# A change to a kernel

A Trainium2 kernel in raw Bass for eight cores. Each change is traced through the code before it is run; then its result is given, and at the end why.

## The inputs

From the reference program:

~~~python
D_MODEL = 1024
BATCH = 8
SEQ = 2048
DEPTH = 1
DEC_BATCH = 128
DEC_SEQ = 8
PAST_LEN = 16384
MIX_W = D_MODEL
LRU_W = MIX_W // 2
LRU_HEADS = 8
LRU_HD = LRU_W // LRU_HEADS
LRU_C = 8.0
CONV_W = 4
POOL_W = MIX_W - LRU_W
POOL_WINDOWS = (2, 4, 8, 16)
POOL_GROUPS = len(POOL_WINDOWS)
POOL_GW = POOL_W // POOL_GROUPS
POOL_BUF = max(POOL_WINDOWS) - 1
D_FF = ((8 * D_MODEL // 3 + 127) // 128) * 128
FFN_CONV_W = 3
EPS = 1e-6
def setup_inputs(seed: int = 0) -> dict:
    key = jax.random.key(seed)
    ks = iter(jax.random.split(key, 40))
    f32 = jnp.float32
    def nrm(shape, s):
        return jax.random.normal(next(ks), shape, f32) * s
    L = DEPTH
    a0 = jax.random.uniform(next(ks), (L, LRU_W), f32, 0.9, 0.999)
    s = a0 ** (1.0 / LRU_C)
    lam = jnp.log(s) - jnp.log1p(-s)
    return {
        "x_prompt": nrm((BATCH, SEQ, D_MODEL), 1.0),
        "x_sample": nrm((DEC_BATCH, DEC_SEQ, D_MODEL), 1.0),
        "c_prompt": nrm((BATCH, D_MODEL), 1.0),
        "c_sample": nrm((DEC_BATCH, D_MODEL), 1.0),
        "state_conv": nrm((L, DEC_BATCH, CONV_W - 1, LRU_W), 1.0),
        "state_lru": nrm((L, DEC_BATCH, LRU_W), 0.5),
        "state_pool": nrm((L, DEC_BATCH, POOL_BUF, POOL_W), 1.0),
        "state_ffn_conv": nrm((L, DEC_BATCH, FFN_CONV_W - 1, 2 * D_FF), 1.0),
        "w_ada": nrm((L, D_MODEL, 6 * D_MODEL), D_MODEL ** -0.5),
        "b_ada": nrm((L, 6 * D_MODEL), 0.01),
        "g_pre1": 1.0 + nrm((L, D_MODEL), 0.1),
        "w_in": nrm((L, D_MODEL, 2 * LRU_W + POOL_W), D_MODEL ** -0.5),
        "w_conv": nrm((L, CONV_W, LRU_W), CONV_W ** -0.5),
        "b_conv": nrm((L, LRU_W), 0.01),
        "w_a": nrm((L, LRU_HEADS, LRU_HD, LRU_HD), LRU_HD ** -0.5),
        "b_a": nrm((L, LRU_W), 0.01),
        "w_i": nrm((L, LRU_HEADS, LRU_HD, LRU_HD), LRU_HD ** -0.5),
        "b_i": nrm((L, LRU_W), 0.01),
        "lam": lam,
        "w_pool": nrm((L, POOL_GROUPS, POOL_GW, POOL_GW), POOL_GW ** -0.5),
        "pool_scale": 1.0 + nrm((L, POOL_W), 0.1),
        "w_out": nrm((L, LRU_W + POOL_W, D_MODEL), (LRU_W + POOL_W) ** -0.5),
        "g_post1": 1.0 + nrm((L, D_MODEL), 0.1),
        "g_pre2": 1.0 + nrm((L, D_MODEL), 0.1),
        "w_up": nrm((L, D_MODEL, 2 * D_FF), D_MODEL ** -0.5),
        "w_fconv": nrm((L, FFN_CONV_W, 2 * D_FF), FFN_CONV_W ** -0.5),
        "b_fconv": nrm((L, 2 * D_FF), 0.01),
        "w_down": nrm((L, D_FF, D_MODEL), D_FF ** -0.5),
        "g_post2": 1.0 + nrm((L, D_MODEL), 0.1),
    }
~~~

## The kernel

This version passes the check below. Parts that the changes do not touch are left out, as marked.

~~~python
import numpy as np
from contextlib import ExitStack
import concourse.bass as bass
import concourse.mybir as mybir
from concourse.bass_utils import run_bass_kernel_spmd
F32 = mybir.dt.float32
BF16 = mybir.dt.bfloat16
AF = mybir.ActivationFunctionType
ALU = mybir.AluOpType
NCORES = 8
D = 1024
SEQ = 2048
DFF = 2816
NJ = 22
TM = 512
NPT = SEQ // TM
NT = NPT + 1
NS = 17
# ... lines 19 to 21 left out
HS = 2 + SEQ
HB = HS + 160
HC = HB + 17
NU = NJ * NT
EPS = 1e-6
# ... lines 27 to 29 left out
SC, SL, SP_, PC, PL, PP, NSM = 0, 192, 256, 1216, 1228, 1232, 1292
# ... lines 31 to 41 left out
class Step:
    def __init__(self, sem):
        self.sem = sem
        self.n = 0
    def inc(self, ins):
        ins.then_inc(self.sem, 1)
        self.n += 1
        return self.n
# ... lines 50 to 57 left out
def build_nc():
    nc = bass.Bass("TRN2", target_bir_lowering=False)
    def din(name, shape, dt=F32):
        return nc.dram_tensor(name, list(shape), dt, kind="ExternalInput").ap()
    def dout(name, shape, dt=F32):
        return nc.dram_tensor(name, list(shape), dt, kind="ExternalOutput").ap()
# ... lines 64 to 79 left out
    yp = dout("yp", [SEQ, D])
    ys = dout("ys", [128, D])
# ... lines 82 to 85 left out
    with ExitStack() as st:
        def at(name, off, shape, dt=F32):
            return nc.alloc_sbuf_tensor_at("sb_" + name, list(shape), dt, offset=BASE + off)
        def sem(name):
            return st.enter_context(nc.semaphore(name))
# ... lines 91 to 99 left out
        w_in_sb = at("w_in_sb", 43584, [128, 12, 8, 128], BF16)
# ... lines 101 to 103 left out
        SC1 = at("SC1", 87616, [128, 1024])
        SC2 = at("SC2", 91712, [128, 1024])
        G1 = at("G1", 95808, [128, 1024])
        hb = at("hb", 99904, [128, 4, 1024], BF16)
# ... lines 108 to 111 left out
        bF = at("bF", 136768, [128, 12, 17])
# ... lines 113 to 121 left out
        xr = at("xr", 188256, [128, 2, 1024])
        xn = at("xn", 196448, [128, 2, 1024])
        rt = at("rt", 204640, [128, 2, 1024])
        stage = at("stage", 7936, [128, 2, 8, 1024], BF16)
        bada = at("bada", 40960, [12, 512])
        silu = at("silu", 2080, [128, 8, 17], BF16)
        sel = at("sel", 2368, [12, 12, 17])
        onerow = at("onerow", 3200, [17, 128])
# ... lines 130 to 135 stand in the diff
        acc = at("acc", 157248, [128, 3, 2, 512])
        stF = at("stF", 169536, [128, 2, NJ, 17, 2])
        NWA = 18
        wdA = at("wdA", 175520, [128, NWA, 1024], BF16)
        wdB = at("wdB", 149056, [128, NJ - NWA, 1024], BF16)
        G2 = at("G2", 16384, [128, 2, 1024])
        x1l = at("x1l", 24576, [128, 4, 1024])
        rt2 = at("rt2", 157248, [128, 2, 1024])
        ps = st.enter_context(nc.psum_tensor("ps", [128, 8, 512], F32))
        d_vecs, d_cst, d_bada, d_sel, d_stm, d_stf = [sem("d_" + n) for n in ("vecs", "cst", "bada", "sel", "stm", "stf")]
        d_gb = [sem("d_gb%d" % i) for i in range(2)]
        d_ada = [sem("d_ada%d" % i) for i in range(2)]
        d_win = [sem("d_win%d" % i) for i in range(2)]
        d_wg, d_wpool, d_wout = sem("d_wg"), sem("d_wpool"), sem("d_wout")
        d_xn = [sem("d_xn%d" % i) for i in range(2)]
        d_x0 = [sem("d_x0%d" % i) for i in range(2)]
        d_xr = [sem("d_xr%d" % i) for i in range(2)]
        d_x1 = [sem("d_x1%d" % i) for i in range(2)]
        d_ms = [sem("d_ms%d" % i) for i in range(2)]
        d_mS1, d_mG, d_mS2 = sem("d_mS1"), sem("d_mG"), sem("d_mS2")
        d_wu = [sem("d_wu%d" % i) for i in range(4)]
# ... lines 157 to 162 stand in the diff
            sem("a_" + n) for n in ("ch", "silu", "bc", "be", "dv", "id", "P", "xc", "gg", "th", "a", "em", "rW", "r2", "r1", "T", "Z", "acc", "gelu", "rF")]
        v_ch, v_init, v_oh, v_dv, v_ada, v_bin, v_sb, v_n1, v_xc, v_pz, v_bt, v_hr, v_mix, v_rw, v_x1, v_n2, v_hw, v_hs, v_c, v_FS, v_F = [
            sem("v_" + n) for n in ("ch", "init", "oh", "dv", "ada", "bin", "sb", "n1", "xc", "pz", "bt", "hr", "mix", "rw", "x1", "n2", "hw", "hs", "c", "FS", "F")]
        g_hc, g_hp, g_tc, g_tp, g_xcb, g_a2, g_hs, g_ms, g_f = [
            sem("g_" + n) for n in ("hc", "hp", "tc", "tp", "xcb", "a2", "hs", "ms", "f")]
        def v_conv(q, k):
            return vecs[:, V_CONV + q * 6 + k: V_CONV + q * 6 + k + 1]
        def v_ffn(h, j, k):
            o = V_FFN + (h * NJ + j) * 4 + k
# ... lines 172 to 176 left out
        def stat(base, i, n=1):
            return stats[:, base + i:base + i + n]
        S_N1, S_W, S_N2, S_F = 0, 17, 34, 51
# ... lines 180 to 195 left out
        def bank2(lo):
            return ps[:, lo:lo + 2, :].rearrange("p a b -> p (a b)")
        def x_rows(k, i):
            if k == 0 and i >= 2:
                return x0b[:, i - 2, :], d_x0[i - 2], 16
            return xn[:, i % 2, :], d_xn[i % 2], 16 * (2 * k + i // 2 if k else 1)
        def turn_bank(n):
            return ps[:, n % 2, :].bitcast(BF16)
        def w_bank(k, i):
            return 6 if k == NPT else (0, 6, 2, 4)[i]
        PARTS = (1, 0, 2, 4, 3, 5)
# ... lines 207 to 215 stand in the diff
            j, r = divmod(n, NT)
            return (j, r) if j == 0 else (j, NPT if r == 0 else r - 1)
        def mixed(j):
            return NPT if j == 0 else NT * j
# ... lines 220 to 223 left out
        def u_ps(n, h, shift):
            b = ps[:, 2 * (n % 4) + h, :]
# ... lines 226 to 233 left out
        def u_pair(n):
            r = 2 * (n % 4)
            return ps[:, r:r + 2, 0:170].rearrange("p h (s w) -> p h s w", w=10)
        def u_of(i):
            return NT * (NJ - 1) + 1 + min(NPT - 1, ((i + 1) * 128 - 1) // STEP)
        def d_bank(i):
            return 2 * ((NU + i) % 4)
        def pe_prog(pe):
            need = Need(pe)
            def ada(pi):
                lo = ada_bank(pi)
# ... lines 245 to 254 stand in the diff
                    need(v_ada, 5)
                if pi in (1, 4):
                    for c in range(8):
                        for k in range(8):
                            ins = pe.matmul(ps[:, lo, c * 17:(c + 1) * 17], lhsT=stage[:, pi % 2, k, c * 128:(c + 1) * 128], rhs=silu[:, k, :],
                                            start=(k == 0), stop=(k == 7))
                    ins.then_inc(p_ada, 1)
                    return
                need(d_bada, 16)
                need(d_sel, 16)
                for half in range(2):
                    pe.matmul(ps[0:17, lo + half, :], lhsT=sel[:, 2 * PARTS[pi] + half, :], rhs=bada[:, :], start=True, stop=False)
                    for k in range(8):
                        ins = pe.matmul(ps[0:17, lo + half, :], lhsT=silu[:, k, :], rhs=stage[:, pi % 2, k, half * 512:(half + 1) * 512],
                                        start=False, stop=(k == 7))
                ins.then_inc(p_ada, 1)
# ... lines 271 to 286 stand in the diff
            def P(k, g):
                N = seqs(k)[0]
                need(d_win[1], 16)
                need(a_gg, 4 * k + 3 + g // 2)
                for kk in range(8):
                    ins = pe.matmul(ps[:, 2 + g, 0:N], lhsT=w_in_sb[:, 8 + g, kk, :], rhs=hT[:, kk, 0:N], start=(kk == 0), stop=(kk == 7))
                ins.then_inc(p_P, 1)
            def Q(k, q):
                N = seqs(k)[0]
                need(d_win[0], 16)
# ... lines 297 to 303 stand in the diff
                    need(a_gg, 4 * k + q - 1)
                for half, sg in ((0, p_X), (1, p_B)):
                    for kk in range(8):
                        ins = pe.matmul(ps[:, 2 + 2 * (q % 2) + half, 0:N], lhsT=w_in_sb[:, 4 * half + q, kk, :], rhs=hT[:, kk, 0:N],
                                        start=(kk == 0), stop=(kk == 7))
                    ins.then_inc(sg, 1)
            def gates(k, q):
# ... lines 311 to 319 stand in the diff
                ins.then_inc(p_Gt, 1)
            def Z(k, g):
# ... lines 322 to 329 stand in the diff
                need(a_Z, 4 * k + g - 1)
                pe.matmul(ps[:, 6 + g % 2, 0:N], lhsT=wpool_sb[:, g, :], rhs=pzin[:, g, 0:N], start=True, stop=True).then_inc(p_Z, 1)
            def W(k, i):
                lo = w_bank(k, i)
                need(d_wout, 16)
                need(a_Z, 4 * k + 4)
                need(v_mix, 4 * k + 4)
                if lo == 0:
                    need(a_T, last_turn(k))
                    need(v_ada, 6)
                elif lo == 6:
                    need(a_th, 4 * min(k + 1, NT - 1) + 4)
                else:
                    need(a_P, 4 * min(k + 1, NT - 1) + 4)
                for half in range(2):
                    for kk in range(8):
                        ins = pe.matmul(ps[:, lo + half, :], lhsT=mixT[:, kk, i * 128:(i + 1) * 128], rhs=w_out_sb[:, kk, half * 512:(half + 1) * 512],
                                        start=(kk == 0), stop=(kk == 7))
                ins.then_inc(p_W, 1)
            def T(key):
                kind, k, i = key
                n = TURN[key]
                need(a_id, 1)
                if kind == 1:
                    pe.wait_ge(v_n1, sub(k, i) + 1)
# ... lines 355 to 369 stand in the diff
                for c in range(8):
                    ins = pe.transpose(out=tb[:, c * 128:(c + 1) * 128], in_=hb[:, slot, c * 128:(c + 1) * 128], identity=identb[:])
                ins.then_inc(p_T, 1)
            def shift_up():
                need(d_wu[0], 16)
                need(g_ms, 1)
                need(v_rw, sub(NPT - 1, 3) + 1)
                need(a_P, 4 * NT)
                for h in range(2):
                    for kk in range(8):
                        ins = pe.matmul(ps[:, 4 + h, 0:17], lhsT=wu[:, 0, kk, h, :], rhs=h2T[:, kk, HB:HC], start=(kk == 0), stop=(kk == 7))
                ins.then_inc(p_be, 1)
            def U(n):
# ... lines 383 to 386 left out
                need(a_T, TURN[2, i, 3] if i < NPT else len(TURN))
                if n == 0:
                    need(a_T, TURN[2, NPT - 1, 3])
                if n == 1:
                    need(v_rw, sub(NPT - 1, 3) + 1)
                    need(a_P, 4 * NT)
                if n == 2:
                    need(a_be, 3)
                if n == 3:
                    need(v_rw, NS)
                for h in range(2):
# ... lines 398 to 400 left out
                    for kk in range(8):
                        ins = pe.matmul(ps[:, 2 * (n % 4) + h, 0:N], lhsT=wu[:, j % 4, kk, h, :], rhs=h2T[:, kk, c0:c0 + N], start=(kk == 0), stop=(kk == 7))
                    ins.then_inc(p_U, 1)
            def Dn(i):
                r = d_bank(i)
                need(d_wdA, 16)
                need(g_f, u_of(i) + 1)
# ... lines 408 to 413 stand in the diff
                    wd = wdA[:, j, :] if j < NWA else wdB[:, j - NWA, :]
                    for half in range(2):
                        ins = pe.matmul(ps[:, r + half, :], lhsT=fT[:, j, i * 128:(i + 1) * 128], rhs=wd[:, half * 512:(half + 1) * 512],
                                        start=(j == 0), stop=(j == NJ - 1))
# ... lines 418 to 434 stand in the diff
                    gates(k, 2)
                    P(k, 0)
                    P(k, 1)
                    gates(k, 3)
                    P(k, 2)
# ... lines 440 to 448 stand in the diff
                    if has(k - 1, i):
                        W(k - 1, i)
                if k < NT:
# ... lines 452 to 455 left out
                    for g in range(4):
                        Z(k, g)
# ... lines 458 to 463 stand in the diff
                U(n)
            T((2, NPT, 0))
            for n in range(4, NU):
                U(n)
            for i in range(NS):
                Dn(i)
        def act_prog(act):
            need = Need(act)
            ch = Step(a_ch)
            def rstd(base, i, n, c, done):
                act.wait_ge(a_ch, c)
                c = ch.inc(act.activation(out=stat(base, i, n), in_=stat(base, i, n), func=AF.Ln, scale=1.0 / D, bias=EPS))
                act.wait_ge(a_ch, c)
                act.activation(out=stat(base, i, n), in_=stat(base, i, n), func=AF.Exp, scale=-0.5).then_inc(done, 1)
            def norm1(k, i0):
# ... lines 479 to 481 left out
                for i in range(i0, i0 + n):
                    rows, done, cnt = x_rows(k, i)
                    need(a_ch, ch.n)
# ... lines 485 to 503 left out
            def evT(key):
                kind, k, i = key
# ... lines 506 to 509 left out
                src = turn_bank(n).rearrange("p (c t) -> p c t", c=8)
# ... lines 511 to 517 left out
                else:
                    need(g_ms, 1)
                    dst = h2T[:, :, HS:HB].rearrange("p c (s w) -> p c s w", w=10)
                    for c in range(8):
                        ins = act.copy(out=dst[:, c, :, 2:10], in_=src[:, c, :].rearrange("p (s w) -> p s w", w=8))
                    ins.then_inc(a_T, 1)
            def spread(pi, dst):
                act.wait_ge(p_bc, WIDE[pi] + 1)
                act.copy(out=dst[:], in_=bank2(wide_bank(pi))).then_inc(a_bc, 1)
# ... lines 527 to 538 left out
            def evQ(k, q):
# ... lines 540 to 552 left out
                act.activation(out=xc[:, q, 0:N], in_=ps[:, b, 0:N], func=AF.Identity, scale=v_conv(q, 3),
                               bias=dvec[:, 24 + q:25 + q] if k < NPT else v_conv(q, 4)).then_inc(a_xc, 1)
# ... lines 555 to 557 left out
                act.activation(out=gg[:, q, 0:N], in_=ps[:, b + 1, 0:N], func=AF.Gelu_apprx_tanh,
                               bias=bF[:, 4 + q, 0:1] if k < NPT else 0.0).then_inc(a_gg, 1)
            def tanh(k, q):
                N = seqs(k)[0]
# ... lines 562 to 566 left out
            def decay(k, q):
                if not has(k):
                    return
                N = seqs(k)[0]
                act.wait_ge(a_th, 4 * k + q + 1)
                act.activation(out=thr[:, q, 0:N], in_=thr[:, q, 0:N], func=AF.Exp, scale=hcl(q), bias=hcl(q)).then_inc(a_a, 1)
            def mult(k, p):
                if not has(k):
                    return
                N = seqs(k)[0]
# ... lines 577 to 581 left out
            def evZ(k, g):
                N = seqs(k)[0]
# ... lines 584 to 596 left out
            def shifted_bias(j):
# ... lines 598 to 605 left out
                act.copy(out=shup[:], in_=ps[:, r:r + 2, o:o + 17]).then_inc(a_be, 1)
                for h in range(2):
                    src = ps[:, r + h, o:o + 1]
                    act.activation(out=beff[:, j % 2, h:h + 1], in_=src, func=AF.Identity, scale=wsum[:, h, j:j + 1], bias=v_ffn(h, j, 3)).then_inc(a_be, 1)
            def conv0(n):
# ... lines 611 to 613 left out
                for h in range(2):
                    act.wait_ge(p_U, 2 * n + h + 1)
                    need(g_f, n - 2)
                    need(v_hr, 4 * NT)
                    if i == NPT:
                        need(v_hw, j + 1)
                        bias = v_ffn(h, j, 3)
                    else:
                        need(a_be, 3 * j + 3)
                        bias = beff[:, j % 2, h:h + 1]
                    act.activation(out=u_acc(n, h), in_=u_ps(n, h, 0), func=AF.Identity, scale=v_ffn(h, j, 2), bias=bias).then_inc(a_acc, 1)
# ... lines 625 to 627 left out
            def resF(i):
                act.wait_ge(p_D, i + 1)
                need(v_F, i - 1)
                if i == 0:
                    need(g_f, NU)
                c = ch.inc(act.activation(out=rt2[:, i % 2, :], in_=bank2(d_bank(i)), func=AF.Square, accum_out=stat(S_F, i)))
                rstd(S_F, i, 1, c, a_rF)
            act.dma_start(out=bada[:], in_=bada_d).then_inc(d_bada, 16)
            act.dma_start(out=sel[:].rearrange("p a b -> p (a b)"), in_=sel_d).then_inc(d_sel, 16)
            act.dma_start(out=xr[0:17, 0, :], in_=gvec_d[0:1, :].to_broadcast([17, D])).then_inc(d_gb[0], 16)
# ... lines 638 to 643 stand in the diff
            spread(0, SC1)
            for i in range(4):
                evT((1, 0, i))
            setup2()
            for k in range(NT):
# ... lines 649 to 663 left out
                decay(k, 2)
                decay(k, 3)
                sqW(k - 1, 1)
# ... lines 667 to 675 stand in the diff
                norm2(k - 1, 1)
                sqW(k - 1, 2)
                norm1(k + 1, 2)
# ... lines 679 to 683 left out
                norm2(k - 1, 2)
                norm2(k - 1, 3)
                evT((1, k + 1, 2))
# ... lines 687 to 692 stand in the diff
            conv0(1)
            norm2(NPT, 0)
            gelu(0)
# ... lines 696 to 698 left out
            gelu(2)
            evT((2, NPT, 0))
            for n in range(4, NU):
# ... lines 702 to 709 stand in the diff
            def setup():
                c = ch.inc(v.memset(onerow[:], 0.0))
                v.wait_ge(v_ch, c)
                v.memset(onerow[0:1, :], 1.0).then_inc(v_oh, 1)
            def setup2():
                v.wait_ge(d_vecs, 16)
                taps = vecs[:, V_FFN:V_FFN + 176].rearrange("p (h j k) -> p h j k", h=2, k=4)
                c = ch.inc(v.tensor_tensor(out=wsum[:], in0=taps[:, :, :, 0], in1=taps[:, :, :, 1], op=ALU.add))
                v.wait_ge(v_ch, c)
                v.tensor_tensor(out=wsum[:], in0=wsum[:], in1=taps[:, :, :, 2], op=ALU.add)
                v.tensor_scalar(out=dv4[:, 0, :], in0=vg3[:, :, 0], scalar1=0.5, scalar2=None, op0=ALU.mult)
                v.tensor_scalar(out=dv4[:, 1, :], in0=vg3[:, :, 1], scalar1=0.5, scalar2=None, op0=ALU.mult).then_inc(v_dv, 1)
                v.wait_ge(a_dv, 1)
                v.tensor_scalar(out=dv4[:, 3, :], in0=dvec[:, 20:24], scalar1=-4.0, scalar2=None, op0=ALU.mult).then_inc(v_dv, 1)
# ... lines 724 to 731 stand in the diff
                        need(p_bc, r - 1)
                    out = rt[0:17, r % 2, :]
                    need(d_gb[r % 2], 16 * (1 + r // 2))
                    if pi in (0, 3):
                        v.scalar_tensor_tensor(out=out, in0=src, scalar=1.0, in1=xr[0:17, r % 2, :], op0=ALU.add, op1=ALU.mult).then_inc(v_ada, 1)
                    else:
                        v.tensor_tensor(out=out, in0=src, in1=xr[0:17, r % 2, :], op=ALU.mult).then_inc(v_ada, 1)
                    return
                need(d_vecs, 16)
                src = ps[:, lo, 0:136].rearrange("p (c s) -> p c s", c=8)
                o = V_BADA + (0 if pi == 1 else 8)
                bias = vecs[:, o:o + 8].unsqueeze(2).to_broadcast([128, 8, 17])
                v.tensor_tensor(out=shT[:] if pi == 1 else sh2T[:], in0=src, in1=bias, op=ALU.add).then_inc(v_ada, 1)
# ... lines 745 to 751 stand in the diff
                taps = vecs[:, V_CONV:V_CONV + 24].rearrange("p (q k) -> p q k", k=6)
                c = ch.inc(v.tensor_tensor(out=dvec[:, 24:28], in0=bF[:, 0:4, 0], in1=taps[:, :, 3], op=ALU.mult))
                v.wait_ge(v_ch, c)
                v.tensor_tensor(out=dvec[:, 24:28], in0=dvec[:, 24:28], in1=taps[:, :, 4], op=ALU.add).then_inc(v_bin, 1)
            def seq_bias(c, bank, done, cnt):
                v.wait_ge(done, cnt)
                p3 = v3(ps[:, bank, 0:128], NPT)
                v.tensor_tensor(out=p3, in0=p3, in1=bF[:, c, 1:17].unsqueeze(2).to_broadcast([128, 16, 8]), op=ALU.add).then_inc(v_sb, 1)
            def n1(k, i):
# ... lines 761 to 765 left out
                else:
                    need(a_bc, 1)
                if sub(k, i) >= 2:
                    need(p_T, TURN[(1, k, i - 2) if i >= 2 else (1, k - 1, i + 2)])
                v.scalar_tensor_tensor(out=hb[:, i % 2, :], in0=x_rows(k, i)[0], scalar=stat(S_N1, sub(k, i)), in1=SC1[:], op0=ALU.mult, op1=ALU.mult).then_inc(v_n1, 1)
            def pool_adds(k, g):
# ... lines 772 to 775 left out
                v.wait_ge(a_P, 4 * k + g + 1)
# ... lines 777 to 780 left out
                lo = 16 - w
                for l in range(1, g + 2):
                    sh = 2 ** (l - 1)
                    lo = lo + sh
# ... lines 785 to 789 left out
                ins = v.scalar_tensor_tensor(out=v3(pzin[:, g, 0:N], k), in0=cur[:, :, 15:15 + TS], scalar=1.0 / w, in1=e3[:, :, 15:15 + TS],
# ... lines 791 to 811 left out
            def btA(k, q):
                if not has(k):
                    return
                N = seqs(k)[0]
# ... lines 816 to 818 left out
            def btB(k, q):
# ... lines 820 to 824 left out
                if k < NPT:
                    v.tensor_tensor(out=thi[:, q, 0:N], in0=thi[:, q, 0:N], in1=mbuf[:, q, 0:N], op=ALU.mult).then_inc(v_bt, 1)
# ... lines 827 to 835 left out
            def scan(k, q):
                if not has(k):
                    return
                N = seqs(k)[0]
# ... lines 840 to 842 left out
                v.tensor_tensor_scan(out=xc[:, q, 0:N], data0=thr[:, q, 0:N], data1=thi[:, q, 0:N], initial=init, op0=ALU.mult, op1=ALU.add).then_inc(v_hr, 1)
            def mix(k, q):
                if not has(k):
                    return
                N = seqs(k)[0]
# ... lines 848 to 850 left out
                v.tensor_tensor(out=mixT[:, q, 0:N], in0=xc[:, q, 0:N], in1=gg[:, q, 0:N], op=ALU.mult).then_inc(v_mix, 1)
            def resid(k, i):
# ... lines 853 to 856 left out
                need(*((d_mG, 16) if k == NPT else (a_bc, 2)))
                if s >= 2:
                    need(v_x1, s - 1)
# ... lines 860 to 866 stand in the diff
            def n2(k, i):
                if not has(k, i):
                    return
                s = sub(k, i)
                v.wait_ge(a_r2, s + 1)
                need(v_x1, s + 1)
# ... lines 873 to 879 stand in the diff
                need(d_stf, 16)
                need(a_be, 3 * j + 3)
                c = ch.inc(v.tensor_tensor(out=u_pair(n), in0=u_pair(n), in1=shup[:].unsqueeze(3).to_broadcast([128, 2, 17, 10]), op=ALU.add))
# ... lines 883 to 888 left out
            def taps(n):
                j = u_ji(n)[0]
                c = [0, 0]
                for h in range(2):
                    v.wait_ge(a_acc, 2 * n + h + 1)
                    a = u_acc(n, h)
                    c[h] = ch.inc(v.scalar_tensor_tensor(out=a, in0=u_ps(n, h, 1), scalar=v_ffn(h, j, 1), in1=a, op0=ALU.mult, op1=ALU.add))
                for h in range(2):
                    v.wait_ge(v_ch, c[h])
                    a = u_acc(n, h)
                    v.scalar_tensor_tensor(out=a, in0=u_ps(n, h, 2), scalar=v_ffn(h, j, 0), in1=a, op0=ALU.mult, op1=ALU.add).then_inc(v_c, 1)
# ... lines 900 to 905 left out
            def resF(i):
                v.wait_ge(a_rF, i + 1)
                need(d_G2, 32)
                v.scalar_tensor_tensor(out=rt2[:, i % 2, :], in0=bank2(d_bank(i)), scalar=stat(S_F, i), in1=G2[:, i // 16, :], op0=ALU.mult, op1=ALU.mult).then_inc(v_FS, 1)
# ... lines 910 to 922 stand in the diff
            for k in range(NT):
                for q in range(4):
                    if k == NPT:
# ... lines 926 to 941 stand in the diff
                for q in range(4):
                    btA(k, q)
# ... lines 944 to 955 left out
                scan(k, 3)
                resid(k - 1, 2)
# ... lines 958 to 976 stand in the diff
                need(p_ada, pi - 1)
                g.dma_start(out=stage[:, pi % 2], in_=w_ada[PARTS[pi]].rearrange("k p n -> p k n")).then_inc(d_ada[pi % 2], 16)
            def halo_p(k, c):
                need(v_init, 1)
                need(v_pz, 4 * k + c - 1)
                if k < NPT:
                    need(g_tp, 4 * (k - 1) + c + 1)
                    src = stM[:, PP + c * 15: PP + (c + 1) * 15].rearrange("p (s r) -> p s r", s=1)
                else:
                    need(d_stm, 16)
                    need(g_tp, 4 * k + c - 1)
                    src = stM[:, SP_ + c * 240: SP_ + (c + 1) * 240].rearrange("p (s r) -> p s r", r=15)
                g.tensor_copy(out=pool3(k, c)[:, :, 0:15], in_=src).then_inc(g_hp, 1)
            def tail_p(k, c):
                TS = seqs(k)[2]
                g.wait_ge(a_P, 4 * k + c + 1)
                g.wait_ge(g_hp, 4 * k + c + 1)
                if k < NPT:
                    dst = stM[:, PP + c * 15: PP + (c + 1) * 15].rearrange("p (s r) -> p s r", s=1)
                else:
                    dst = stM[:, SP_ + c * 240: SP_ + (c + 1) * 240].rearrange("p (s r) -> p s r", r=15)
                g.tensor_copy(out=dst, in_=pool3(k, c)[:, :, TS:TS + 15]).then_inc(g_tp, 1)
            def halo_c(k, q):
                need(v_init, 1)
                need(v_xc, 4 * k + q - 1)
                if k < NPT:
                    need(g_tc, 4 * (k - 1) + q + 1)
                    src = stM[:, PC + q * 3: PC + q * 3 + 3].rearrange("p (s r) -> p s r", s=1)
                else:
                    need(d_stm, 16)
                    src = stM[:, SC + q * 48: SC + (q + 1) * 48].rearrange("p (s r) -> p s r", r=3)
                g.tensor_copy(out=conv3(k, q)[:, :, 0:3], in_=src).then_inc(g_hc, 1)
            def tail_c(k, q):
                TS = seqs(k)[2]
                g.wait_ge(a_xc, 4 * k + q + 1)
                g.wait_ge(g_hc, 4 * k + q + 1)
                if k < NPT:
                    dst = stM[:, PC + q * 3: PC + q * 3 + 3].rearrange("p (s r) -> p s r", s=1)
                else:
                    dst = stM[:, SC + q * 48: SC + (q + 1) * 48].rearrange("p (s r) -> p s r", r=3)
                g.tensor_copy(out=dst, in_=conv3(k, q)[:, :, TS:TS + 3]).then_inc(g_tc, 1)
            def xcast(k, q):
                N = seqs(k)[0]
# ... lines 1020 to 1022 left out
            def decay2(k, q):
                if not has(k):
                    return
                N = seqs(k)[0]
                g.wait_ge(a_a, 4 * k + q + 1)
                need(v_bt, 4 * (k - 1) + q + 1)
                g.tensor_tensor(out=mbuf[:, q, 0:N], in0=thr[:, q, 0:N], in1=thr[:, q, 0:N], op=ALU.mult).then_inc(g_a2, 1)
# ... lines 1030 to 1038 left out
            def load_u(j):
                if j < 2:
                    need(p_P, 4 * NT)
                elif j < 4:
                    need(v_hr, 4 * NT)
                else:
                    need(p_U, 2 * NT * (j - 3))
                g.dma_start(out=wu[:, j % 4].rearrange("p k h c -> p (k h c)"), in_=w_up[j]).then_inc(d_wu[j % 4], 16)
            def f(n):
                j, i = u_ji(n)
                c0, N = (STEP * i, STEP) if i < NPT else (STEP * NPT, NMIX)
                g.wait_ge(a_gelu, n + 1)
# ... lines 1051 to 1065 stand in the diff
                    g.wait_ge(v_ada, 5)
                    g.memset(h2T[:, :, HS:HB], 0.0)
                    for r in range(2):
                        g.tensor_scalar(out=h2T[:, :, r], in0=sh2T[:, :, 0], scalar1=-1.0, scalar2=None, op0=ALU.mult)
# ... lines 1070 to 1105 left out
            g.dma_start(out=wdA[:].rearrange("p j n -> p (j n)"), in_=w_down[:, 0:NWA * 1024]).then_inc(d_wdA, 16)
# ... lines 1107 to 1113 left out
        def sp_prog(sp):
# ... lines 1115 to 1121 left out
            def load_xr(k, i):
# ... lines 1123 to 1129 left out
                sp.dma_start(out=xr[:, i % 2, :], in_=src_x(k, i)).then_inc(d_xr[i % 2], 16)
            def spill(k, i):
                if not has(k, i):
                    return
                sp.wait_ge(v_x1, sub(k, i) + 1)
                sp.dma_start(out=x1scr[sub(k, i)], in_=xr[:, i % 2, :]).then_inc(d_x1[i % 2], 16)
            def sample_rows(dst, r, done):
                sp.dma_start(out=dst, in_=modscr[r, 1:17, :].unsqueeze(1).to_broadcast([16, 8, D])).then_inc(done, 16)
            def save_mod(pi):
                r = ROWS[pi]
                sp.wait_ge(v_ada, pi + 1)
                sp.dma_start(out=modscr[r], in_=rt[0:17, r % 2, :]).then_inc(d_ms[r % 2], 16)
            def load_g(gi, slot):
                sp.dma_start(out=xr[0:17, slot, :], in_=gvec_d[gi:gi + 1, :].to_broadcast([17, D])).then_inc(d_gb[slot], 16)
            sp.dma_start(out=cst[:], in_=cst_d).then_inc(d_cst, 16)
            sp.dma_start(out=vecs[:], in_=vecs_d).then_inc(d_vecs, 16)
            load_xn(0, 0)
            sp.dma_start(out=x0b[:, 0, :], in_=src_x(0, 2)).then_inc(d_x0[0], 16)
# ... lines 1148 to 1159 left out
            for k in range(1, NT + 1):
                if k == NPT - 1:
                    sp.wait_ge(p_ada, 6)
                    sp.wait_ge(p_bc, 3)
                    sp.wait_ge(p_bin, 2)
                    sp.wait_ge(g_ms, 1)
                    sp.dma_start(out=stM[:, 0:PC], in_=stm_in).then_inc(d_stm, 16)
                    sp.wait_ge(v_n1, 4 * NPT)
# ... lines 1168 to 1178 stand in the diff
                spill(k - 1, 1)
                load_xn(k + 1, 2)
                load_xn(k + 1, 3)
# ... lines 1182 to 1187 left out
            sp.wait_ge(v_bt, 4 * NT)
            sp.wait_ge(p_Gt, 4 * NT)
            sp.wait_ge(g_tc, 4 * NT)
            sp.dma_start(out=stF[:].rearrange("p h j s r -> p (h j s r)"), in_=stf_in).then_inc(d_stf, 16)
            sp.wait_ge(g_hs, 4 * NT)
            sp.wait_ge(g_tp, 4 * NT)
            sp.dma_start(out=st_out[:, 0:NSM], in_=stM[:]).then_inc(d_so, 16)
            sp.wait_ge(p_U, 2 * NU)
            sp.dma_start(out=G2[:, 0, :], in_=modscr[3, 0:1, :].to_broadcast([128, D])).then_inc(d_G2, 16)
            sample_rows(G2[:, 1, :], 3, d_G2)
            def load_x1(i):
                if i >= 4:
                    sp.wait_ge(d_y[i % 4], 16 * (i // 4))
# ... lines 1201 to 1203 left out
                sp.dma_start(out=x1l[:, i % 4, :], in_=x1scr[i]).then_inc(d_xl[i % 4], 16)
            for i in range(4):
                load_x1(i)
            sp.wait_ge(v_hs, NJ)
# ... lines 1208 to 1215 stand in the diff
            for i in range(4):
                sp.wait_ge(d_y[i], 16 * len(range(i, NS, 4)))
        with nc.Block() as block:
# ... lines 1219 to 1324 left out
~~~

## The check

Each version is built for the chip and then run in the instruction-level simulator with its race detector on. The run must end, and the outputs must be finite and agree with the reference within bounds. A version can fail by a data race, a semaphore race, a deadlock, NaN or inf, wrong values, a read of memory that it has not written, or a refusal by the build. The simulator fills memory that was never written with NaN and refuses most reads of bytes that still belong to an earlier tile. The race detector takes semaphore waits and drains, with what follows from them, as order. Queue order serves between TensorE's matmuls and transposes, except in the row-tile case below; on another engine it does not order a compute instruction's write after an earlier compute instruction's read, whatever the distance. It also counts as data races, when nothing orders them, two engines on one PSUM bank and 32-partition quadrant, reads included; two matmuls from different row tiles of one tiling mode into one bank and quadrant; and two Pool instructions in which different Q7 cores both read or both write the same 16 partitions, the cores being counted from each operand's start partition. A wait on an engine's compute instruction covers its earlier compute instructions. Most reads of SBUF or PSUM bytes last written under another tensor's name are refused, padding included.

## Change 1, to the kernel above

~~~diff
--- before.py
+++ after.py
@@ -130,6 +130,8 @@
         shT = at("shT", 3712, [128, 8, 17], BF16)
         sh2T = at("sh2T", 4000, [128, 8, 17], BF16)
         cst = at("cst", 128576, [128, NC_])
+        G1s = xn[:, 1, :]
+        SC2s = SC1
         x0b = at("x0b", 165440, [128, 2, 1024])
         fT = at("fT", 43584, [128, NJ, NS * 128], BF16)
         wu = at("wu", 140864, [128, 4, 8, 2, 128], BF16)
@@ -157,6 +159,7 @@
         d_wdA, d_wdB, d_G2, d_so = sem("d_wdA"), sem("d_wdB"), sem("d_G2"), sem("d_so")
         d_xl = [sem("d_xl%d" % i) for i in range(4)]
         d_y = [sem("d_y%d" % i) for i in range(4)]
+        d_ylast = sem("d_ylast")
         p_ada, p_bin, p_be, p_bc, p_T, p_P, p_X, p_B, p_Gt, p_Z, p_W, p_U, p_D = [
             sem("p_" + n) for n in ("ada", "bin", "be", "bc", "T", "P", "X", "B", "Gt", "Z", "W", "U", "D")]
         a_ch, a_silu, a_bc, a_be, a_dv, a_id, a_P, a_xc, a_gg, a_th, a_a, a_em, a_rW, a_r2, a_r1, a_T, a_Z, a_acc, a_gelu, a_rF = [
@@ -207,9 +210,9 @@
         ROWS = {0: 0, 2: 1, 3: 2, 5: 3}
         WIDE = {0: 0, 2: 1, 3: 2}
         def ada_bank(pi):
-            return {1: 4, 3: 6}.get(pi, 0)
+            return {1: 7, 2: 4, 3: 6}.get(pi, 0)
         def wide_bank(pi):
-            return 2 if pi == 3 else 0
+            return {2: 2, 3: 6}.get(pi, 0)
         def last_turn(k):
             return max(TURN[key] for kk in range(-1, k + 1) for key in turns(kk))
         def u_ji(n):
@@ -245,10 +248,9 @@
                 need(a_silu, 1)
                 need(d_ada[pi % 2], 16 * (pi // 2 + 1))
                 if pi == 2:
-                    need(a_T, last_turn(-1))
-                    need(a_bc, 1)
+                    need(a_P, 4)
                 elif pi == 3:
-                    need(a_th, 4)
+                    need(a_Z, 4)
                 elif pi == 4:
                     need(a_T, last_turn(0))
                 elif pi == 5:
@@ -271,16 +273,16 @@
             def shift_in(b):
                 need(v_ada, 2)
                 need(d_win[b], 16)
+                if b == 1:
+                    need(a_T, last_turn(-1))
                 for c in ((0, 1, 2, 3, 4, 5, 6, 7), (8, 9, 10, 11))[b]:
                     for k in range(8):
-                        ins = pe.matmul(ps[:, 6 + b, (c % 8) * 17:(c % 8 + 1) * 17], lhsT=w_in_sb[:, c, k, :], rhs=shT[:, k, :], start=(k == 0), stop=(k == 7))
+                        ins = pe.matmul(ps[:, (6, 0)[b], (c % 8) * 17:(c % 8 + 1) * 17], lhsT=w_in_sb[:, c, k, :], rhs=shT[:, k, :], start=(k == 0), stop=(k == 7))
                 ins.then_inc(p_bin, 1)
             def bcast(pi):
                 lo = wide_bank(pi)
                 need(v_oh, 1)
                 need(v_ada, pi + 1)
-                if pi == 3:
-                    need(a_P, 4)
                 for half in range(2):
                     ins = pe.matmul(ps[:, lo + half, :], lhsT=onerow[:, :], rhs=rt[0:17, ROWS[pi] % 2, half * 512:(half + 1) * 512], start=True, stop=True)
                 ins.then_inc(p_bc, 1)
@@ -297,7 +299,7 @@
                 if q < 2:
                     need(a_T, max(TURN[1, k, i] for i in range(nsub(k))))
                     if k == 1:
-                        need(a_bc, 3)
+                        need(a_bc, 2)
                     need(v_rw, sub(k - 2, 3) + 1)
                     need(a_P, 4 * k)
                 else:
@@ -311,9 +313,11 @@
                 N = seqs(k)[0]
                 need(d_wg, 16)
                 pe.wait_ge(g_xcb, 4 * k + q + 1)
-                need(v_bin, 2)
+                need(v_bin, 1)
                 need(a_th, 4 * k + q)
                 need(a_Z, 4 * k)
+                if k == 1:
+                    need(a_bc, 3)
                 need(v_rw, sub(k - 2, 1) + 1)
                 for gate in range(2):
                     ins = pe.matmul(ps[:, 6 + gate, 0:N], lhsT=wg_sb[:, 2 * q + gate, :], rhs=xcb[:, q % 2, 0:N], start=True, stop=True)
@@ -322,8 +326,6 @@
                 N = seqs(k)[0]
                 need(d_wpool, 16)
                 pe.wait_ge(v_pz, 4 * k + g + 1)
-                if k == 0:
-                    need(v_ada, 4)
                 need(a_th, 4 * k + 4)
                 if k >= 1:
                     need(v_rw, sub(k - 1, 1) + 1)
@@ -355,15 +357,15 @@
                 else:
                     pe.wait_ge(v_n2, sub(k, i) + 1)
                 need(a_T, n - 2)
+                if k == 1 and kind == 1:
+                    need(v_bin, 2)
                 if k == 0 and kind == 1:
                     need(a_bc, 1)
                 elif key == (2, NPT, 0):
                     need(v_c, 2)
                 else:
                     it = k - 1 if kind == 1 else k + 1
-                    if it == 0:
-                        need(a_bc, 2)
-                    else:
+                    if it >= 1:
                         need(v_rw, sub(it - 1, 0) + 1)
                 tb = turn_bank(n)
                 slot = 2 * (kind - 1) + i % 2
@@ -408,6 +410,14 @@
                 if i < 4:
                     need(v_c, 2 * (NU - 4 + i) + 2)
                 need(v_FS, i - 3)
+                if i == NS - 1:
+                    for half in range(2):
+                        for j in range(NJ):
+                            wd = wdA[:, j, :] if j < NWA else wdB[:, j - NWA, :]
+                            ins = pe.matmul(ps[:, r + half, :], lhsT=fT[:, j, i * 128:(i + 1) * 128], rhs=wd[:, half * 512:(half + 1) * 512],
+                                            start=(j == 0), stop=(j == NJ - 1))
+                        ins.then_inc(p_D, 1)
+                    return
                 for j in range(NJ):
                     if j == NWA:
                         need(d_wdB, 16)
@@ -418,17 +428,18 @@
                 ins.then_inc(p_D, 1)
             ada(0)
             bcast(0)
-            ada(1)
             for key in turns(-1):
                 T(key)
-            shift_in(0)
             for k in range(NT + 1):
                 if k < NT:
                     Q(k, 0)
                     Q(k, 1)
                     if k == 0:
+                        ada(1)
+                        shift_in(0)
+                    gates(k, 0)
+                    if k == 0:
                         shift_in(1)
-                    gates(k, 0)
                     Q(k, 2)
                     gates(k, 1)
                     Q(k, 3)
@@ -440,9 +451,6 @@
                     P(k, 3)
                     if k == 0:
                         ada(2)
-                        bcast(2)
-                        ada(3)
-                        bcast(3)
                     if k == 1:
                         ada(5)
                 for i in range(4):
@@ -458,6 +466,9 @@
                     for key in rest:
                         T(key)
                 if k == 0:
+                    bcast(2)
+                    ada(3)
+                    bcast(3)
                     ada(4)
             shift_up()
             for n in range(4):
@@ -638,6 +649,21 @@
             act.dma_start(out=xr[0:17, 1, :], in_=gvec_d[1:2, :].to_broadcast([17, D])).then_inc(d_gb[1], 16)
             act.dma_start(out=xn[:, 1, :], in_=src_x(0, 1)).then_inc(d_xn[1], 16)
             act.dma_start(out=x0b[:, 1, :], in_=src_x(0, 3)).then_inc(d_x0[1], 16)
+            def resF_last():
+                i = NS - 1
+                r = d_bank(i)
+                act.wait_ge(p_D, NS)
+                need(v_F, i - 1)
+                c = ch.inc(act.activation(out=rt2[:, i % 2, 0:512], in_=ps[:, r, :], func=AF.Square, accum_out=stat(S_F, i)))
+                act.wait_ge(a_ch, c)
+                c = ch.inc(act.activation(out=stat(S_F, i + 1), in_=stat(S_F, i), func=AF.Identity, scale=1.0 / D, bias=EPS))
+                act.wait_ge(p_D, NS + 1)
+                act.wait_ge(a_ch, c)
+                c = ch.inc(act.activation(out=rt2[:, i % 2, 512:1024], in_=ps[:, r + 1, :], func=AF.Square, accum_out=stat(S_F, i)))
+                act.wait_ge(a_ch, c)
+                c = ch.inc(act.activation(out=stat(S_F, i), in_=stat(S_F, i), func=AF.Ln, scale=1.0 / D, bias=stat(S_F, i + 1)))
+                act.wait_ge(a_ch, c)
+                act.activation(out=stat(S_F, i), in_=stat(S_F, i), func=AF.Exp, scale=-0.5).then_inc(a_rF, 1)
             setup()
             norm1(0, 0)
             norm1(0, 2)
@@ -667,9 +693,6 @@
                 mult(k, 0)
                 norm1(k + 1, 0)
                 mult(k, 1)
-                if k == 0:
-                    spread(2, G1)
-                    spread(3, SC2)
                 evT((1, k + 1, 0))
                 evT((1, k + 1, 1))
                 norm2(k - 1, 0)
@@ -687,6 +710,9 @@
                 evT((1, k + 1, 3))
                 evT((2, k - 1, 2))
                 evT((2, k - 1, 3))
+                if k == 0:
+                    spread(2, G1)
+                    spread(3, SC2)
             shifted_bias(0)
             sqW(NPT, 0)
             conv0(0)
@@ -702,8 +728,12 @@
                 conv0(n)
                 gelu(n - 1)
             gelu(NU - 1)
-            for i in range(NS):
+            for i in range(NS - 1):
                 resF(i)
+            resF_last()
+            act.wait_ge(v_F, NS + 1)
+            act.dma_start(out=ys[:, 512:1024], in_=x1l[:, (NS - 1) % 4, 512:1024]).then_inc(d_ylast, 16)
+            act.wait_ge(d_ylast, 16)
         def dve_prog(v):
             need = Need(v)
             ch = Step(v_ch)
@@ -724,8 +754,8 @@
             def ev_ada(pi):
                 v.wait_ge(p_ada, pi + 1)
                 lo = ada_bank(pi)
-                src = ps[0:17, lo:lo + 2, :].rearrange("p a b -> p (a b)")
                 if pi in ROWS:
+                    src = ps[0:17, lo:lo + 2, :].rearrange("p a b -> p (a b)")
                     r = ROWS[pi]
                     need(d_ms[r % 2], 16 * (r // 2))
                     if r >= 2:
@@ -745,7 +775,7 @@
             def ev_bin(b):
                 v.wait_ge(p_bin, b + 1)
                 if b == 1:
-                    v.tensor_copy(out=bF[:, 8:12, :], in_=ps[:, 7, 0:68].rearrange("p (c s) -> p c s", c=4)).then_inc(v_bin, 1)
+                    v.tensor_copy(out=bF[:, 8:12, :], in_=ps[:, 0, 0:68].rearrange("p (c s) -> p c s", c=4)).then_inc(v_bin, 1)
                     return
                 c = ch.inc(v.tensor_copy(out=bF[:, 0:8, :], in_=ps[:, 6, 0:136].rearrange("p (c s) -> p c s", c=8)))
                 v.wait_ge(v_ch, c)
@@ -860,7 +890,7 @@
                 else:
                     need(d_ms[i % 2], 32)
                     need(p_bc, 3)
-                v.scalar_tensor_tensor(out=rt[:, i % 2, :], in0=bank2(w_bank(k, i)), scalar=stat(S_W, s), in1=G1[:], op0=ALU.mult, op1=ALU.mult).then_inc(v_rw, 1)
+                v.scalar_tensor_tensor(out=rt[:, i % 2, :], in0=bank2(w_bank(k, i)), scalar=stat(S_W, s), in1=G1s if k == NPT else G1[:], op0=ALU.mult, op1=ALU.mult).then_inc(v_rw, 1)
                 v.wait_ge(v_rw, s + 1)
                 v.wait_ge(d_xr[i % 2], 16 * (2 * k + i // 2 + 1))
                 v.tensor_tensor(out=xr[:, i % 2, :], in0=rt[:, i % 2, :], in1=xr[:, i % 2, :], op=ALU.add).then_inc(v_x1, 1)
@@ -873,7 +903,7 @@
                 need(*((d_mS2, 16) if k == NPT else (a_bc, 3)))
                 if s >= 2:
                     need(p_T, TURN[(2, k, i - 2) if i >= 2 else (2, k - 1, i + 2)])
-                v.scalar_tensor_tensor(out=hb[:, 2 + i % 2, :], in0=xr[:, i % 2, :], scalar=stat(S_N2, s), in1=SC2[:], op0=ALU.mult, op1=ALU.mult).then_inc(v_n2, 1)
+                v.scalar_tensor_tensor(out=hb[:, 2 + i % 2, :], in0=xr[:, i % 2, :], scalar=stat(S_N2, s), in1=SC2s[:] if k == NPT else SC2[:], op0=ALU.mult, op1=ALU.mult).then_inc(v_n2, 1)
             def hwrite(n):
                 j = u_ji(n)[0]
                 v.wait_ge(p_U, 2 * n + 2)
@@ -910,13 +940,22 @@
                 v.wait_ge(v_FS, i + 1)
                 v.wait_ge(d_xl[i % 4], 16 * (i // 4 + 1))
                 v.tensor_tensor(out=x1l[:, i % 4, :], in0=rt2[:, i % 2, :], in1=x1l[:, i % 4, :], op=ALU.add).then_inc(v_F, 1)
+            def resF_last():
+                i = NS - 1
+                v.wait_ge(a_rF, i + 1)
+                for h in range(2):
+                    cols = slice(h * 512, (h + 1) * 512)
+                    v.scalar_tensor_tensor(out=rt2[:, i % 2, cols], in0=ps[:, d_bank(i) + h, :], scalar=stat(S_F, i), in1=G2[:, 1, cols], op0=ALU.mult, op1=ALU.mult).then_inc(v_FS, 1)
+                    v.wait_ge(v_FS, NS + h)
+                    v.wait_ge(d_xl[i % 4], 16 * (i // 4 + 1))
+                    v.tensor_tensor(out=x1l[:, i % 4, cols], in0=rt2[:, i % 2, cols], in1=x1l[:, i % 4, cols], op=ALU.add).then_inc(v_F, 1)
             setup()
             ev_ada(0)
             n1(0, 0)
             n1(0, 1)
-            ev_ada(1)
             n1(0, 2)
             n1(0, 3)
+            ev_ada(1)
             ev_bin(0)
             v.memset(stM[:, PC:NSM], 0.0).then_inc(v_init, 1)
             setup2()
@@ -926,16 +965,13 @@
                         seq_bias(q, 2 + 2 * (q % 2), p_X, 4 * k + q + 1)
                         seq_bias(4 + q, 3 + 2 * (q % 2), p_B, 4 * k + q + 1)
                     conv(k, q)
-                    if k == 0 and q == 1:
+                    if k == 0 and q == 2:
                         ev_bin(1)
                 if k == NPT:
                     for g in range(4):
                         seq_bias(8 + g, 2 + g, p_P, 4 * k + g + 1)
                 for g in range(4):
                     pool_adds(k, g)
-                if k == 0:
-                    ev_ada(2)
-                    ev_ada(3)
                 if k == 1:
                     ev_ada(5)
                 resid(k - 1, 0)
@@ -958,19 +994,23 @@
                 resid(k - 1, 3)
                 for q in range(4):
                     mix(k, q)
+                if k == 0:
+                    ev_ada(2)
                 n1(k + 1, 2)
                 n1(k + 1, 3)
                 n2(k - 1, 2)
                 n2(k - 1, 3)
                 if k == 0:
+                    ev_ada(3)
                     ev_ada(4)
             resid(NPT, 0)
             unit(0)
             n2(NPT, 0)
             for n in range(1, NU):
                 unit(n)
-            for i in range(NS):
+            for i in range(NS - 1):
                 resF(i)
+            resF_last()
         def pool_prog(g):
             need = Need(g)
             def ada(pi):
@@ -1051,15 +1091,15 @@
                 g.wait_ge(v_c, 2 * n + 2)
                 g.tensor_tensor(out=fT[:, j, c0:c0 + N], in0=acc[:, n % 3, 0, 0:N], in1=acc[:, n % 3, 1, 0:N], op=ALU.mult).then_inc(g_f, 1)
             ada(0)
-            ada(1)
             wi = w_in_sb[:].rearrange("p c k n -> p (c k n)")
             g.dma_start(out=wi[:, 0:8192], in_=w_in[:, 0:8192]).then_inc(d_win[0], 16)
+            ada(1)
             g.dma_start(out=wi[:, 8192:12288], in_=w_in[:, 8192:12288]).then_inc(d_win[1], 16)
             g.dma_start(out=wg_sb[:].rearrange("p k n -> p (k n)"), in_=wg_d).then_inc(d_wg, 16)
             g.dma_start(out=wpool_sb[:].rearrange("p k n -> p (k n)"), in_=wpool_d).then_inc(d_wpool, 16)
             ada(2)
+            ada(3)
             g.dma_start(out=w_out_sb[:].rearrange("p k n -> p (k n)"), in_=w_out).then_inc(d_wout, 16)
-            ada(3)
             for k in range(NT):
                 if k == 2:
                     g.wait_ge(p_ada, 6)
@@ -1168,11 +1208,10 @@
                     sp.wait_ge(d_ms[0], 32)
                     sp.wait_ge(d_ms[1], 32)
                     sample_rows(SC1[:], 0, d_mS1)
-                if k == NT:
-                    sp.wait_ge(v_rw, 4 * NPT)
-                    sample_rows(G1[:], 1, d_mG)
-                    sp.wait_ge(v_n2, 4 * NPT)
-                    sample_rows(SC2[:], 2, d_mS2)
+                    sample_rows(G1s, 1, d_mG)
+                if k == NPT:
+                    sp.wait_ge(v_n1, NS)
+                    sample_rows(SC2s[:], 2, d_mS2)
                 load_xr(k - 1, 0)
                 load_xr(k - 1, 1)
                 spill(k - 1, 0)
@@ -1208,8 +1247,10 @@
             sp.dma_start(out=st_out[:, NSM:NST], in_=stF[:].rearrange("p h j s r -> p (h j s r)")).then_inc(d_so, 16)
             for i in range(NS):
                 sp.wait_ge(v_F, i + 1)
-                dst = ys if i == NS - 1 else yp[i * 128:(i + 1) * 128, :]
-                sp.dma_start(out=dst, in_=x1l[:, i % 4, :]).then_inc(d_y[i % 4], 16)
+                if i == NS - 1:
+                    sp.dma_start(out=ys[:, 0:512], in_=x1l[:, i % 4, 0:512]).then_inc(d_y[i % 4], 16)
+                else:
+                    sp.dma_start(out=yp[i * 128:(i + 1) * 128, :], in_=x1l[:, i % 4, :]).then_inc(d_y[i % 4], 16)
                 if i >= 1 and i + 3 < NS:
                     load_x1(i + 3)
             sp.wait_ge(d_so, 32)
~~~

### Trace

1. The hunks, in order.
 - Names: `G1s = xn[:, 1, :]`, `SC2s = SC1`, semaphore `d_ylast`.
 - Banks: `ada_bank` 1→7, 2→4; `wide_bank` 2→2, 3→6.
 - PE `ada(2)`, `ada(3)` waits become `a_P` 4 and `a_Z` 4.
 - `shift_in(1)` moves to bank 0; `bcast(3)` loses its `a_P` wait.
 - Q, gates, Z and T waits are changed.
 - `Dn(16)` goes half by half, with two `p_D` increments.
 - PE order: `ada(1)`/`shift_in` go into k=0; `bcast(2)`, `ada(3)`, `bcast(3)` go to its end.
 - ACT: `resF_last`, spreads moved to the end of k=0, a second `ys` DMA.
 - DVE: `ev_ada`/`ev_bin` moved, `resid`/`n2` use the new names, `resF_last` added.
 - Pool: load order. SP: modulation loads moved, `ys` split.

2. PE order in k=0 and its banks: `ada(0)` 0-1, `bcast(0)` 0-1, four turns on 0/1, Q0 2-3, Q1 4-5, `ada(1)` 7, `shift_in(0)` 6, `gates(0,0)` 6-7, `shift_in(1)` 0. Is bank 7 free for gates? `shift_in(0)` has `need(v_ada, 2)`, so `ev_ada(1)` has read bank 7. Bank 6 is read by `ev_bin(0)`; gates has `need(v_bin, 1)`, incremented after that read. Both are closed.

3. Does the reduced `v_bin` wait leave bank 0 open? `shift_in(1)` writes it after `a_T >= last_turn(-1)`, so the four evacuations are done; `spread(0)` precedes them on ACT. `ev_bin(1)` reads bank 0. The next turns there are the kind-1, k=1 keys, which carry `need(v_bin, 2)`. `ada(4)` on bank 0 comes after them. The bank is ordered.

4. Can `ev_bin(1)` after `conv(0,2)` stall? `conv(0,2)` needs Q(0,2), issued after `shift_in(1)` and without a `v_bin` 2 wait. Its `d_win[1]` load follows `ada(1)` on Pool, with no p_ada wait printed between. The DVE order n1(0,0..3), `ev_ada(1)`, `ev_bin(0)` matches PE, since Q(0,0) needs all four turns. No cycle there.

5. `ada(2)` on banks 4-5 needs `a_P` 4, covering P(0,2), P(0,3). `ev_ada(2)` reads them after `mix(0)`. `bcast(2)` writes 2-3: P(0,0) and P(0,1) are covered by the same `a_P` 4. Q(1,0) on 2-3 needs `a_bc` 2, which is `spread(2, G1)`. Q(1,1) uses 4-5, read by `ev_ada(2)`; `bcast(2)` waited on `v_ada` 3. Closed.

6. `ada(3)` on 6-7 waits `a_Z` 4, so Z(0,0..3) are evacuated, and this is why Z could lose `v_ada` 4. `bcast(3)` reuses 6-7 after `v_ada` 4. `gates(1,q)` needs `a_bc` 3, so `spread(3)` has read them. W(0,1) on 6-7 comes later. `rt` rows: `ev_ada(3)` needs `p_bc` 1, `ev_ada(5)` needs `p_bc` 2. These hold.

7. Does moving `ev_ada(3)` behind n1(1,2), n1(1,3) form a cycle? PE issues `ada(3)` after the turns of k=0, which need those n1; DVE agrees. ACT spreads after `evT((1,1,3))`, which agrees too. SP's `save_mod(3)` waits `v_ada` 4; its place relative to the loads of xn for (1,2) and (1,3) stands in lines 1148 to 1159, left out. Pool's `ada(4)`, `ada(5)` stand in left-out lines as well. The printed lines show no cycle; this remains a risk.

8. Pool `ada(3)` now precedes the `w_out` load and waits `p_ada` 2. PE reaches `ada(1)` after Q(0,1), needing `d_win[0]`, stage and turns, all issued earlier. No stall. `ada(2)` waits `p_ada` 1 before overwriting stage slot 0.

9. `G1s`: SP at k=3 waits `v_n1` 16, which is n1(3,3), the last row read of xn slot 1. ACT's reads in `norm1` precede that n1 through its statistic. Tile 4 has one subtile, in slot 0. `d_ms` 32 on both semaphores covers row 1 of `modscr`. `resid(4,0)` waits `d_mG` 16. The bytes are written under the name xn. wdA spans 175520 to 212384 and covers them, but it also covers xr, which `n2(4,0)` reads after `resid(4,0)`; the wdA guard is in left-out lines and has to cover that later reader.

10. `SC2s`: SP at k=4 waits `v_n1` 17, n1(4,0), the last reader of SC1 as first modulation. That n1 belongs to DVE iteration 3, whose resid(2,·) rows SP loads at k=3, so SP's new wait does not block itself. `n2(4,0)` waits `d_mS2` 16. fT overlaps SC1 from row j=10 on; `f` at n=50 waits `v_c`, long after `n2(4,0)` on DVE. Ordered.

11. `Dn(16)`: NU = 110, (110+16)%4 = 2, so r = 4. The guard `v_FS` 13 is `resF(12)`, the previous user. `p_D` goes 17 after bank 4, 18 after bank 5; ACT reads bank 4 at 17 while PE writes bank 5, different banks. `d_wdB` was already waited for by `Dn(0)`.

12. ACT arithmetic: s0 goes to `stat(S_F,16)`; column `stat(S_F,17)` = s0/D + EPS; s1 overwrites column 16 after the `a_ch` wait; Ln(s1/D + that column), Exp(-0.5). This equals the full rstd. Column 51+17 = 68 is new: the earlier use ends at 67. The width of `stats` is in a left-out line, so this is unproved either way. rt2 slot 0 is guarded by `v_F` 15, which is `resF(14)`.

13. DVE: `v_FS` goes to 17 and 18, waits `NS + h` match; `v_F` goes to 17 and 18. SP sends columns 0:512 at 17, ACT 512:1024 at 18; disjoint bytes. `d_y[0]` sees five DMAs (0,4,8,12,16), matching the final count. `d_ylast` reaches 16 and is waited for. The Trainium skill says a DMA's full 16 means that all data landed.

14. The reordered banks and split tail close on printed waits, and so do the aliased buffers but for the left-out `wdA` guard of step 9. The riskiest new access is the load into `xn[:, 1, :]`, closed by `sp.wait_ge(v_n1, 4 * NPT)`; the left-out SP order, the `wdA` guard and the `stats` width are the residual doubts. The version is expected to pass.

Verdict before the run: it passes the check (chance of passing: 69 in 100).

### Result

The version passed the check.

## Why change 1 passed

A near version deadlocked:

~~~text
DeadlockException: Deadlock detected!
simulate(): machine quiescent with 5 timeline(s) still parked — deadlock:
  Core 0: DVE waits for PE, PE waits for DVE.
  Core 0: DVE is stuck at I-6440 (EventSemaphore, just before kernel.py:774): p_ada (Sem145) is 1 and must be >= 2. PE I-262 (Matmult, kernel.py:261) would add 1, but comes 118 instructions after I-144, where PE is stuck; 4 more instructions would add to it.
  Core 0: PE is stuck at I-144 (EventSemaphore, just before kernel.py:373): v_n1 (Sem185) is 2 and must be >= 3. DVE I-6445 (TensorScalarPtr, kernel.py:800) would add 1, but comes 5 instructions after I-6440, where DVE is stuck; 14 more instructions would add to it.
[cut]
~~~

From that version to this one:

~~~diff
--- before.py
+++ after.py
@@ -954,7 +954,7 @@
             n1(0, 0)
             n1(0, 1)
-            ev_ada(1)
             n1(0, 2)
             n1(0, 3)
+            ev_ada(1)
             ev_bin(0)
             v.memset(stM[:, PC:NSM], 0.0).then_inc(v_init, 1)
~~~

The place that the near version breaks is the start-up order of PE against DVE. The change moves PE's `ada(1)` from before the first turns to after `Q(k, 0)` and `Q(k, 1)` of k = 0. `Q(0,0)` needs every turn of the tile evacuated (`a_T`), and the turn of subtile i waits for `v_n1` to reach i + 1. So PE cannot issue `ada(1)` before all four `n1(0, i)` are done.

DVE runs its program in order, and `ev_ada(1)` begins with `v.wait_ge(p_ada, pi + 1)`, that is 2. In this version it stands after `n1(0, 3)`, so nothing that the first four turns need lies behind it.

The near version left it between `n1(0, 1)` and `n1(0, 2)`. Its run shows the cycle: DVE waits with `p_ada` at 1 (from `ada(0)`) for 2, which PE I-262 would add; PE is stuck at I-144 with `v_n1` at 2, needing 3, which DVE I-6445, behind the wait, would add.

In the kernel before the change the same DVE order was harmless, because PE issued `ada(1)` ahead of the turns. The deciding rule, from code and message: a wait on an in-order queue holds everything after it, so the two programs must agree on order.

On a chip. No chip run of this version is shown, and a pass in the simulator leaves that open.

The trace in hindsight. The forecast was right. Step 4 decided it: it set `n1(0,0..3)`, `ev_ada(1)`, `ev_bin(0)` against PE, "since Q(0,0) needs all four turns", which is the relation that the near version broke. Three steps left doubts on left-out lines: step 7 (the place of `save_mod(3)` and Pool's later `ada` calls), step 9 (the `wdA` guard) and step 12 (the width of `stats` for column 68). The passing run settles all three for the simulator: no deadlock, race or refusal by the build was reported. Step 14 named the load into `xn[:, 1, :]` as the riskiest access; the near version's run tests the PE and DVE order instead.

To carry over. When a producer is moved later in one engine's program, list everything that it now stands behind there, and check that its consumer on the other in-order engine comes after all the work which those instructions wait for.
